# A change to a kernel

A Trainium2 kernel in Tile. Each change is traced through the code before it is run; then its result is given, and at the end why.

## The inputs

From the reference program:

~~~python
D_MODEL = 1024
BATCH = 1
SEQ = 512
DEPTH = 2
N_A_LAYERS = DEPTH // 2
N_B_LAYERS = DEPTH - N_A_LAYERS
EPS = 1e-6
EXPAND = 2
CONV_D = EXPAND * D_MODEL
CONV_WIDTH = 3
N_HEADS = 16
HEAD_DIM = D_MODEL // N_HEADS
N_KV_GROUPS = 4
HEADS_PER_GROUP = N_HEADS // N_KV_GROUPS
ATTN_D = N_HEADS * HEAD_DIM
KV_D = N_KV_GROUPS * HEAD_DIM
N_BRANCH = 3
N_KV_STREAMS = 6
ROT_DIM = HEAD_DIM // 4
ROPE_THETA = 500000.0
CMP_BLOCK = 32
CMP_STRIDE = 16
CMP_R = CMP_BLOCK // CMP_STRIDE
CMP_HIDDEN = 4 * HEAD_DIM
SLC_BLOCK = 64
SLC_RATIO = SLC_BLOCK // CMP_STRIDE
N_SELECT = 16
N_LOCAL = 2
WINDOW = 512
Q_BLOCK = 64
FORCE_SCORE = 1e4
kernel_name = "yoco_shortconv_nsa_hybrid"
_drawn_inputs = setup_inputs
def setup_inputs(seed: int = 0) -> dict:
    key = jax.random.key(seed)
    ks = jax.random.split(key, 20)
    f = jnp.float32
    nrm = lambda k, shape, s: jax.random.normal(k, shape, f) * s
    gain = lambda k, shape: 1.0 + 0.01 * jax.random.normal(k, shape, f)
    b_in_cols = ATTN_D + N_HEADS * N_BRANCH + ATTN_D
    return {
        "x": jax.random.normal(ks[0], (BATCH, SEQ, D_MODEL), f),
        "a_norm": gain(ks[1], (N_A_LAYERS, D_MODEL)),
        "a_w_in": nrm(ks[2], (N_A_LAYERS, D_MODEL, 4 * CONV_D), D_MODEL ** -0.5),
        "a_conv_w": nrm(ks[3], (N_A_LAYERS, CONV_WIDTH, CONV_D), CONV_WIDTH ** -0.5),
        "a_w_out": nrm(ks[4], (N_A_LAYERS, CONV_D, D_MODEL), CONV_D ** -0.5),
        "kv_norm": gain(ks[5], (D_MODEL,)),
        "w_kv": nrm(ks[6], (D_MODEL, N_KV_STREAMS * KV_D), D_MODEL ** -0.5),
        "cmp_pos_k": nrm(ks[7], (CMP_BLOCK, HEAD_DIM), 0.1),
        "cmp_w1_k": nrm(ks[8], (CMP_BLOCK * HEAD_DIM, CMP_HIDDEN), (CMP_BLOCK * HEAD_DIM) ** -0.5),
        "cmp_w2_k": nrm(ks[9], (CMP_HIDDEN, HEAD_DIM), CMP_HIDDEN ** -0.5),
        "cmp_pos_v": nrm(ks[10], (CMP_BLOCK, HEAD_DIM), 0.1),
        "cmp_w1_v": nrm(ks[11], (CMP_BLOCK * HEAD_DIM, CMP_HIDDEN), (CMP_BLOCK * HEAD_DIM) ** -0.5),
        "cmp_w2_v": nrm(ks[12], (CMP_HIDDEN, HEAD_DIM), CMP_HIDDEN ** -0.5),
        "b_norm": gain(ks[13], (N_B_LAYERS, D_MODEL)),
        "b_w_in": nrm(ks[14], (N_B_LAYERS, D_MODEL, b_in_cols), D_MODEL ** -0.5),
        "b_w_out": nrm(ks[15], (N_B_LAYERS, ATTN_D, D_MODEL), ATTN_D ** -0.5),
        "final_norm": gain(ks[16], (D_MODEL,)),
    }
def setup_inputs(seed=0):
    import zlib
    import numpy as np
    out = dict(_drawn_inputs(seed))
    spreads = {}
    factors = {'a_norm': 5.101,
     'kv_norm': 64.0,
     'cmp_pos_k': 46.581,
     'cmp_pos_v': 82.17,
     'b_norm': 64.0,
     'final_norm': 187.011}
    for name, (base, spread) in spreads.items():
        noise = np.random.default_rng([zlib.crc32(name.encode()), seed]).standard_normal(out[name].shape)
        drawn = base * np.exp(spread * noise) if base else spread * noise
        out[name] = __import__('jax').numpy.asarray(drawn.astype(out[name].dtype))
    for name, factor in factors.items():
        out[name] = (out[name] * factor).astype(out[name].dtype)
    return out
~~~

## The kernel

This version passes the check below. Parts that the changes do not touch are left out, as marked.

~~~python
from contextlib import ExitStack
import numpy as np
import concourse.bass as bass
import concourse.tile as tile
from concourse import mybir
from concourse._compat import with_exitstack
F32 = mybir.dt.float32
F32R = mybir.dt.float32r
AF = mybir.ActivationFunctionType
OP = mybir.AluOpType
AX = mybir.AxisListType
T, D = 512, 1024
NT, KC = T // 128, D // 128
CD = 2048
NCT = CD // 128
H, G, HD = 16, 4, 64
EPS = 1e-6
BIG = 3e38
C_ID, C_C, C_S, C_CB, C_C1, C_KEEP = 0, 128, 640, 1152, 1280, 1408
C_PM, C_CM, C_END = 1408, 1536, 1664
S_KV, S_B, S_CONV, S_POS = 0, 8, 16, 64
S_A = 96
S_END = 104
NRAW = 3
HP = 30
F0, F1, N0, N1, B0, B1, B2, B3, X0, X1 = -0.011, 0.093, 0.747, 1.016, 0.256, 0.385, 0.175, 1.118, 0.332, -0.006
SC = 3
NQ = (3, 2, 1)
PB = (2, 3, 1, 2)
ORDER = "kkvvkkakbakvvkvcvbdvcvd"
Q0, Z0, Q1, Z1 = 3, 1, 7, 3
A0, A1 = 5, 46
def f(ap):
    return ap.bitcast(F32)
@with_exitstack
def trunk_kernel(
    ctx: ExitStack,
    tc: tile.TileContext,
    x: bass.AP,
    a_w_in: bass.AP,
    a_w_out: bass.AP,
    w_kv: bass.AP,
    w1k: bass.AP,
    w1v: bass.AP,
    w2k: bass.AP,
    w2v: bass.AP,
# ... lines 47 to 52 left out
):
    nc = tc.nc
    pe, act, dve, pool = nc.tensor, nc.scalar, nc.vector, nc.gpsimd
    PSUM = bass.MemoryType.PSUM
    def sb(name, bufs, side="left", stack=ctx):
        return stack.enter_context(tc.tile_pool(name=name, bufs=bufs, side=side, reuse_waits="tile"))
    def ps(name, stack):
        return stack.enter_context(tc.tile_pool(name=name, bufs=1, space=PSUM, reuse_waits="tile"))
# ... lines 61 to 63 left out
    x2 = keep.tile([128, NT, D], F32, name="x2")
    hh = keep.tile([128, KC, T], F32R, name="hh")
    hl = keep.tile([128, KC, T], F32R, name="hl")
    cs = keep.tile([128, C_KEEP], F32, name="cs")
    sm = keep.tile([128, S_END], F32, name="sm")
    eps = keep.tile([128, 1], F32, name="eps")
    stat = keep.tile([128, 16], F32, name="stat")
    causal = keep.tile([128, T], F32, name="causal")
    perm = keep.tile([128, 128], F32R, name="perm")
    bq = keep.tile([128, KC], F32, name="bq")
# ... lines 74 to 77 left out
    act.activation(stat[:, 15:16], eps, AF.Sqrt)
    def row_units(w, c0, a=KC, b=128, r0=0):
        return w[r0:r0 + a * 128, c0:c0 + b].rearrange("(a p) b -> p a b", p=128)
    class Stream:
        def __init__(self):
            self.units, self.tiles, self.raws, self.at, self.ld = [], [], [], 0, 0
        def add(self, src, a, b, gain=None, pool_=None, tag="w", lo=None, parts=1):
            self.units.append((src, a, b, gain, pool_, tag, lo or dve, parts))
        def add_ready(self, src, a, b):
            self.units.append((src, a, b))
        def load(self, upto):
            while self.ld < min(upto, len(self.units)):
# ... lines 90 to 95 left out
                r = rawp.tile([128, a, b], F32, name="raw", padded_shape=[128, a, 1024 // a])
# ... lines 97 to 100 left out
        def split(self, upto):
            while self.at < min(upto, len(self.units)):
                self.load(self.at + 1)
                if len(self.units[self.at]) == 3:
                    src, a, b = self.units[self.at]
                    h = wp.tile([128, a, b], F32R, name="wh")
                    l = wp.tile([128, a, b], F32R, name="wl")
# ... lines 108 to 115 left out
                h = q.tile([128, a, b], F32R, name=tag + "h")
                l = q.tile([128, a, b], F32R, name=tag + "l")
# ... lines 118 to 126 left out
        def split_in_parts(self):
            _, a, b, _, _, _, _, parts = self.units[self.at]
            r = self.raws[self.at]
            h = wp.tile([128, a, b], F32R, name="wh")
            l = wp.tile([128, a, b], F32R, name="wl")
            self.tiles.append((h, l))
            self.at += 1
            w = a // parts
            def part(i):
                c = slice(i * w, i * w + w)
                pin(dve.tensor_copy(h[:, c], r[:, c]))
                pin(pool.tensor_sub(l[:, c], r[:, c], f(h[:, c])))
            return part
        def get(self, i, ahead=2):
            self.load(i + ahead + NRAW)
            self.split(i + 1 + ahead)
            return self.tiles[i]
    pin = tc.keep_in_program_order
    def mm3(o, terms, pin=lambda ins: ins):
        n = 3 * len(terms)
        i = 0
        for (ah, al), (bh, bl) in terms:
            for a, b in ((ah, bh), (ah, bl), (al, bh)):
                pin(pe.matmul(o, lhsT=a, rhs=b, start=(i == 0), stop=(i == n - 1)))
                i += 1
    def proj(psum, w):
        wh, wl = w
        mm3(psum, [((wh[:, k, :], wl[:, k, :]), (hh[:, k, :], hl[:, k, :])) for k in range(KC)])
    def rstd(t):
        act.activation(stat[:, 4 + t:5 + t], stat[:, t:t + 1], AF.Sqrt, bias=eps, scale=1.0 / D)
        dve.reciprocal(stat[:, 8 + t:9 + t], stat[:, 4 + t:5 + t])
        return stat[:, 8 + t:9 + t]
    def to_columns(xn, t, psum):
        for half in range(2):
            p = psum.tile([128, 4, 128], F32, name="mm")
            for k in range(4):
                pe.transpose(p[:, k, :], xn[:, (half * 4 + k) * 128:(half * 4 + k + 1) * 128], ident)
            dst = (slice(None), slice(half * 4, half * 4 + 4), slice(t * 128, (t + 1) * 128))
            act.activation(hh[dst], p, AF.Copy)
            dve.tensor_sub(hl[dst], p, f(hh[dst]))
    ws = Stream()
    kd = ctx.enter_context(tc.tile_pool(name="kd", bufs=1, space=bass.MemoryType.DRAM))
    k_dram = kd.tile([2, 2, G * HD, T], F32, name="k_dram")
    NB = 6 * G
    wd = kd.tile([NB, 128, 2, 1024], F32, name="w_dram")
    ready = {}
    class Ahead:
        def __init__(self):
            self.units, self.slots, self.at, self.out = [], {}, 0, 0
        def add(self, key, src, a, b, gain=None):
            ready[key] = (wd[len(self.units)], a, b)
            self.units.append((src, a, b, gain))
        def load(self, n):
            if n < len(self.units):
                src, a, b, _ = self.units[n]
                r = vwp.tile([128, 2, a, b], F32, name=("vh0", "vl0", "vh1", "vl1")[n % 4])
                with tc.issue_after(ws.last.ins):
                    nc.sync.dma_start(r[:, 1], src)
                self.slots[n] = r
        def tick(self):
            n = self.at
            if n == 0:
                self.load(0)
                self.load(1)
            self.load(n + 2)
            if n < len(self.units):
                _, a, b, gain = self.units[n]
                r = self.slots[n]
                if gain is not None:
                    pool.tensor_mul(r[:, 1], r[:, 1], gain[:, :, None].to_broadcast([128, a, b]))
                act.activation(r[:, 0].bitcast(F32R), r[:, 1], AF.Copy)
                dve.tensor_sub(r[:, 1].bitcast(F32R), r[:, 1], r[:, 0])
            if 0 < n <= len(self.units):
                nc.sync.dma_start(wd[n - 1], self.slots.pop(n - 1).rearrange("p s a b -> p s (a b)"))
            self.at += 1
        def upto(self, share):
            while self.at < share * (len(self.units) + 1):
                self.tick()
    vw_stack = ExitStack()
    vwp = sb("vw", 1, "right", vw_stack)
    ps_stack = ExitStack()
    psum = ps_stack.enter_context(tc.tile_pool(name="ps_a", bufs=8, space=PSUM, reuse_waits="tile"))
# ... lines 209 to 213 left out
    if True:
# ... lines 215 to 230 left out
        def load_x(t):
            nc.sync.dma_start(x2[:, t, :], x[t * 128:(t + 1) * 128, :])
# ... lines 233 to 239 left out
        for _ in range(4):
            p = psum.tile([128, 512], F32, name="mm")
            pe.matmul(p[:, :T - 128], lhsT=causal[:, :128], rhs=causal[:, :T - 128], start=True, stop=True)
        def norm_tile(t):
            xn = ap_.tile([128, D], F32, name="xn")
            act.activation(xn, x2[:, t, :], AF.Square, accum_out=stat[:, t:t + 1])
            dve.tensor_scalar(xn, x2[:, t, :], rstd(t), None, op0=OP.mult)
            return xn
        early = {}
        def early_half(half, m):
            c = slice(half * 256, half * 256 + 256)
            if half == 0:
                early[m] = psum.tile([128, T], F32, name="mm")
            wh, wl = ws.tiles[index["in", m, 0]]
            mm3(early[m][:, c], [((wh[:, k, :], wl[:, k, :]), (hh[:, k, c], hl[:, k, c])) for k in range(KC)], pin)
        def first_norm(t):
            xn = ap_.tile([128, D], F32, name="xn")
            pin(act.activation(xn, x2[:, t, :], AF.Square, accum_out=stat[:, t:t + 1]))
            pin(act.activation(stat[:, 4 + t:5 + t], stat[:, t:t + 1], AF.Sqrt, bias=eps, scale=1.0 / D))
            pin(dve.reciprocal(stat[:, 8 + t:9 + t], stat[:, 4 + t:5 + t]))
            pin(dve.tensor_scalar(xn, x2[:, t, :], stat[:, 8 + t:9 + t], None, op0=OP.mult))
            return xn
        def to_columns_scaled(xns, half, between=lambda k: None):
            ps_ = [psum.tile([128, 2, 256], F32, name="mm") for _ in range(KC // 2)]
# ... lines 264 to 289 left out
        pm = rawp.tile([128, C_END - C_KEEP], F32, name="raw", padded_shape=[128, 1024])
# ... lines 291 to 296 left out
        def conv_tile(c):
            w = [sm[:, S_CONV + 3 * c + k:S_CONV + 3 * c + k + 1] for k in range(3)]
            for m in (1, 2, 3, 0):
                if c == 0 and m in early:
                    p = early[m]
                else:
                    p = psum.tile([128, T], F32, name="mm")
                    proj(p, ws.get(index["in", m, c]))
                if m == 1:
                    cc = tp_.tile([128, T], F32, name="cc")
                    act.activation(cc, p, AF.Copy)
                elif m == 2:
                    vp = tp_.tile([128, T + 2], F32, name="vp")
                    pool.memset(vp[:, 0:2], 0.0)
                    dve.tensor_mul(vp[:, 2:], p, cc)
                    cv = tp_.tile([128, T], F32, name="cv")
# ... lines 313 to 315 left out
                elif m == 3:
                    sz = tp_.tile([128, T], F32, name="sz")
                    act.activation(sz, p, AF.Silu)
                else:
                    dve.tensor_mul(cv, p, cv)
                    dve.tensor_mul(cv, cv, sz)
                    yh = ap_.tile([128, T], F32R, name="yh", bufs=5)
                    yl = ap_.tile([128, T], F32R, name="yl", bufs=5)
                    act.activation(yh, cv, AF.Copy)
                    dve.tensor_sub(yl, cv, f(yh))
                    ys[c] = (yh, yl)
                yield
        def out_tile(i, t):
            w = [ws.get(index["out", c]) for c in (2 * i, 2 * i + 1)]
            for d in range(2):
                p = psum.tile([128, 512], F32, name="mm")
# ... lines 332 to 341 left out
        def v_unit(s, c0s):
            n = sum(w for _, _, w, _ in c0s)
            h = vwp.tile([128, KC, n], F32R, name=f"vh{s}")
            l = vwp.tile([128, KC, n], F32R, name=f"vl{s}")
            at = 0
            for src, c0, w, gain in c0s:
                r = rawp.tile([128, KC, w], F32, name="raw", padded_shape=[128, KC, 128])
                nc.sync.dma_start(r, row_units(src, c0, KC, w))
                pool.tensor_mul(r, r, gain[:, :, None].to_broadcast([128, KC, w]))
                act.activation(h[:, :, at:at + w], r, AF.Copy)
                dve.tensor_sub(l[:, :, at:at + w], r, f(h[:, :, at:at + w]))
                at += w
            vw[s] = (h, l)
        gkv, gb = sm[:, S_KV:S_KV + KC], sm[:, S_B:S_B + KC]
        ah = Ahead()
        for g in range(G):
            for j in range(2):
                ah.add(("q", g, j), row_units(b_w_in, g * 256 + j * 128), KC, 128, bq)
                ah.add(("z", g, j), row_units(b_w_in, 1072 + g * 256 + j * 128), KC, 128, gb)
                ah.add(("o", g, j), b_w_out[(2 * g + j) * 128:(2 * g + j + 1) * 128, :].rearrange("p (a b) -> p a b", a=1), 1, 1024)
        seen = 0
        for i in range(NCT // 2):
            n = 0
            if i == NCT // 2 - 2:
                v_unit(0, [(w_kv, 768, 128, gkv), (w_kv, 896, 128, gkv)])
                v_unit(1, [(w_kv, 1280, 128, gkv), (w_kv, 1408, 128, gkv), (b_w_in, 1024, 48, gb)])
            for c in (2 * i, 2 * i + 1):
                for _ in conv_tile(c):
                    n += 1
                    seen += 1
                    ah.upto(min(1.0, max(0.0, (seen - A0) / (A1 - A0))))
                    if seen == 4:
                        start_stack.close()
# ... lines 375 to 379 left out
    vt = kvp.tile([128, NT, 2, G, 128], F32R, name="vt")
    gates = kvp.tile([128, NT, 48], F32, name="gates")
    bs = Stream()
    bi = {}
    def add(key, *a, **k):
        bi[key] = len(bs.units)
        bs.add(*a, **k)
    def add_c(st, j):
        add(("c" + st, j), row_units(w_kv, (0 if st == "k" else 256) + j * 128), KC, 128, gkv)
    def add_w1(st, j):
        add(("w1" + st, j), row_units(w1k if st == "k" else w1v, 0, 4, 256, j * 512), 4, 256)
    def add_rk(s, j):
        add(("rk", s, j), row_units(w_kv, 512 + 512 * s + j * 128), KC, 128, gkv)
    for i, st in enumerate(ORDER):
        n = ORDER[:i].count(st)
        if st in "kv":
            if n in (0, 1):
                add_c(st, n)
            elif n in (3, 4):
# ... lines 399 to 402 left out
    def add_b(k, g):
        for j in range(2):
            bi[k, g, j] = len(bs.units)
            bs.add_ready(*ready[k, g, j])
    add_b("q", 0)
    for g in range(G):
# ... lines 409 to 414 left out
    def rope(p, psum, nb, tmp, hi, lo, eng=dve):
        sw = psum.tile([128, T], F32, name="mm", bufs=nb)
        pe.matmul(sw, lhsT=perm, rhs=hi, start=True, stop=False)
        pe.matmul(sw, lhsT=perm, rhs=lo, start=False, stop=True)
        t1 = tmp.tile([128, T], F32, name="t1")
        t2 = tmp.tile([128, T], F32, name="t2")
        dve.tensor_mul(t1, p, cs[:, C_C:C_C + T])
        dve.tensor_mul(t2, sw, cs[:, C_S:C_S + T])
        eng.tensor_add(t1, t1, t2)
        return t1
    def v_tile(t):
        ts_ = slice(t * 128, (t + 1) * 128)
        for s in range(2):
            wh, wl = vw[s]
            n = 256 + 48 * s
            p = psum.tile([128, 512], F32, name="mm")
            mm3(p[:, :n], [((hh[:, k, ts_], hl[:, k, ts_]), (wh[:, k, :], wl[:, k, :])) for k in range(KC)])
            pv = p[:, :256].rearrange("p (g d) -> p g d", g=G)
            act.activation(vt[:, t, s, :, 0:HD], pv, AF.Copy)
            dve.tensor_sub(vt[:, t, s, :, HD:], pv, f(vt[:, t, s, :, 0:HD]))
            if s == 1:
                act.activation(gates[:, t, :], p[:, 256:304], AF.Copy)
    last = NCT // 2 - 1
    xns = {}
    for t in range(NT):
# ... lines 440 to 443 left out
        xns[t] = norm_tile(t)
    bs.load(2)
    v_tile(0)
    to_columns(xns[2], 2, psum)
# ... lines 448 to 454 left out
    kc = kvp2.tile([128, G, 2, 64], F32R, name="kc")
    vc = kvp2.tile([128, 2, G, 128], F32R, name="vc")
    b_stack = ExitStack()
    bp = sb("b", 1, "right", b_stack)
    dve.memset(f(kc), 0.0)
    dve.memset(f(vc), 0.0)
    def compress(st):
        im = bp.tile([128, 16, 128], F32, name="im", bufs=2)
        imv = im.rearrange("p m (g n) -> p m g n", g=G)
        pool.memset(imv[:, :, :, 31:32], 0.0)
        for j in range(2):
            p = psum.tile([128, T], F32, name="mm")
            proj(p, bs.get(bi["c" + st, j]))
            kt = bp.tile([128, 2, T // 2], F32, name="kt", bufs=2)
            halves = p.rearrange("p (u l) -> p l u", l=2)
            for gh in range(2):
                for lp in range(2):
                    act.activation(kt[lp * 64:lp * 64 + 64, gh], halves[gh * 64:gh * 64 + 64, lp], AF.Copy)
            kv_ = kt.rearrange("p g (n m) -> p m g n", m=8)
            for mh in range(2):
                pos0 = S_POS + (0 if st == "k" else 16) + mh * 8
                pos = sm[:, pos0:pos0 + 8, None, None].to_broadcast([128, 8, 2, 31])
                dve.tensor_add(imv[:, mh * 8:mh * 8 + 8, 2 * j:2 * j + 2, 0:31], kv_[:, :, :, mh:mh + 31], pos)
            yield
        imh = bp.tile([128, 16, 128], F32R, name="imh", bufs=2)
        iml = bp.tile([128, 16, 128], F32R, name="iml", bufs=2)
        for q in range(2):
            act.activation(imh[:, 8 * q:8 * q + 8], im[:, 8 * q:8 * q + 8], AF.Copy)
            dve.tensor_sub(iml[:, 8 * q:8 * q + 8], im[:, 8 * q:8 * q + 8], f(imh[:, 8 * q:8 * q + 8]))
        w2r = bp.tile([128, 2, HD], F32, name="w2r")
        nc.scalar.dma_start(w2r, (w2k if st == "k" else w2v).rearrange("(a p) b -> p a b", p=128))
        w2h = bp.tile([128, 2, 2, HD], F32R, name="w2h", bufs=2)
        w2l = bp.tile([128, 2, 2, HD], F32R, name="w2l", bufs=2)
        src = w2r[:, :, None, :].to_broadcast([128, 2, 2, HD])
        act.activation(w2h, src, AF.Copy)
        dve.tensor_sub(w2l, src, f(w2h))
        yield
        p = psum.tile([128, 512], F32, name="mm")
        for j in range(4):
            wh, wl = bs.get(bi["w1" + st, j])
            for m in range(4):
                i0 = 4 * j + m
                for i, (a, b) in enumerate(((imh, wh), (imh, wl), (iml, wh))):
                    pe.matmul(p[:, :256], lhsT=a[:, i0, :], rhs=b[:, m, :], start=(i0 == 0 and i == 0), stop=(i0 == 15 and i == 2))
            if j == 1:
                yield
        hid = bp.tile([128, 256], F32, name="hid")
        act.activation(hid, p[:, :256], AF.Gelu_apprx_tanh)
        yield
        pt = psum.tile([128, 2, 128], F32, name="mm", padded_shape=[128, 4, 128])
        for j in range(2):
            pe.transpose(pt[:, j, :], hid[:, j * 128:(j + 1) * 128], ident)
        hth = bp.tile([128, 2, 128], F32R, name="hth")
        htl = bp.tile([128, 2, 128], F32R, name="htl")
        act.activation(hth, pt, AF.Copy)
        dve.tensor_sub(htl, pt, f(hth))
        if st == "k":
            yield
            p = psum.tile([128, 128], F32, name="mm", padded_shape=[128, 512])
            mm3(p, [((w2h[:, j].rearrange("p r d -> p (r d)"), w2l[:, j].rearrange("p r d -> p (r d)")), (hth[:, j, :], htl[:, j, :])) for j in range(2)])
            pg = p.rearrange("p (g n) -> p g n", g=G)
            for r in range(2):
                rows = slice(64 * r, 64 * r + 64)
                cols = slice(32 * r, 32 * r + 32)
                act.activation(kc[rows, :, 0, cols], pg[rows], AF.Copy)
                dve.tensor_sub(kc[rows, :, 1, cols], pg[rows], f(kc[rows, :, 0, cols]))
        else:
            yield
            p = psum.tile([HD, 128], F32, name="mm", padded_shape=[128, 512])
            mm3(p, [((w2h[:, j, 0, :], w2l[:, j, 0, :]), (hth[:, j, :], htl[:, j, :])) for j in range(2)])
            vT = bp.tile([HD, G, 4, 32], F32, name="vT")
            act.activation(vT, p.rearrange("p (g n) -> p g n", g=G)[:, :, None, :].to_broadcast([HD, G, 4, 32]), AF.Copy)
            yield
            p = psum.tile([128, G, HD], F32, name="mm", padded_shape=[128, 8, HD])
# ... lines 529 to 535 left out
    def rope_keys(s, j):
        p = psum.tile([128, T], F32, name="mm")
        proj(p, bs.get(bi["rk", s, j]))
        hi = bp.tile([128, T], F32R, name="khi", bufs=2)
        lo = bp.tile([128, T], F32R, name="klo", bufs=2)
# ... lines 541 to 544 left out
        hi = bp.tile([128, T], F32R, name="rhi", bufs=2)
        lo = bp.tile([128, T], F32R, name="rlo", bufs=2)
# ... lines 547 to 552 left out
    for i, st in enumerate("abcd"):
# ... lines 554 to 556 left out
    for st in ORDER:
# ... lines 558 to 561 left out
    psum = ps("ps_c", ctx)
    K = {}
    def load_k(g):
        K[g] = []
        for i, nm in enumerate(("kh", "kl")):
            k = cp.tile([128, 2, T], F32R, name=nm, bufs=2)
            for r in range(2):
                nc.gpsimd.dma_start(k[64 * r:64 * r + 64], k_dram[:, i, g * HD:(g + 1) * HD].rearrange("s p t -> p s t").bitcast(F32R))
            K[g].append(k)
    QS, PC, SZ, Y = {}, {}, {}, {}
    def q_group(g):
        mb, m1 = (cs[:, c:c + 128].rearrange("p (t n) -> p t n", t=NT)[:, :, None, :].to_broadcast([128, NT, w_, 32])
                  for c, w_ in ((C_CB, 2), (C_C1, 4)))
        e = cp.tile([128, T], F32, name="e").rearrange("p (t h n) -> p t h n", t=NT, h=4)
        for j in range(2):
            p = psum.tile([128, T], F32, name="mm", bufs=PB[3])
# ... lines 578 to 585 left out
            hi = cp.tile([128, T], F32R, name="qhi")
            lo = cp.tile([128, T], F32R, name="qlo")
# ... lines 588 to 591 left out
            sc = psum.tile([128, NT, 2, 64], F32, name="mm", bufs=PB[3])
# ... lines 593 to 601 left out
            for h2 in range(2):
                q = cp.tile([128, T], F32R, name="qs", bufs=6)
# ... lines 604 to 608 left out
        st = cp.tile([128, 3, 16], F32, name="cst")
        dve.tensor_reduce(st[:, 0], ef, axis=AX.X, op=OP.min)
        pool.tensor_sub(ef, st[:, 0, :, None].to_broadcast([128, 16, 32]), ef)
        yield
        yield
        act.activation(e, e, AF.Exp)
        pool.tensor_mul(e, e, m1)
        yield
        yield
        dve.tensor_reduce(st[:, 1], ef, axis=AX.X, op=OP.add)
        dve.tensor_scalar(st[:, 1], st[:, 1], 1e-30, None, op0=OP.max)
        dve.reciprocal(st[:, 2], st[:, 1])
        gv = gates.rearrange("p t (h b) -> p t h b", b=3)[:, :, 4 * g:4 * g + 4, 0]
        dve.tensor_mul(st[:, 2].rearrange("p (t h) -> p t h", t=NT), st[:, 2].rearrange("p (t h) -> p t h", t=NT), gv)
        pool.tensor_mul(ef, ef, st[:, 2, :, None].to_broadcast([128, 16, 32]))
        yield
        pc = cp.tile([128, NT, 4, 2, 32], F32R, name="pc", bufs=1)
        act.activation(pc[:, :, :, 0, :], e, AF.Copy)
        dve.tensor_sub(pc[:, :, :, 1, :], e, f(pc[:, :, :, 0, :]))
        PC[g] = pc
        yield
    def z_group(g):
        z = cp.tile([128, 2, T], F32, name="sz")
        for j in range(2):
            p = psum.tile([128, T], F32, name="mm", bufs=PB[3])
            wh, wl = bs.get(bi["z", g, j])
            n = 0
            for k in range(KC):
                for a, b in ((wh, hh), (wh, hl), (wl, hh)):
                    pe.matmul(p, lhsT=a[:, k, :], rhs=b[:, k, :], start=(n == 0), stop=(n == 23))
                    n += 1
                if k % 2 == 1:
                    if k == KC - 1:
                        act.activation(z[:, j, :], p, AF.Tanh, scale=0.5)
                    yield
            dve.scalar_tensor_tensor(z[:, j, :], z[:, j, :], 1.0, p, op0=OP.add, op1=OP.mult)
            SZ[g] = z
        yield
    def out_group(g, t, parts=((0, 512), (512, 512)), after=lambda c: None):
        w = [bs.get(bi["o", g, j], ahead=1) for j in range(2)]
        yh, yl = Y[g]
        for c0, cn in parts:
            p = psum.tile([128, 512], F32, name="mm", bufs=PB[3])
            n = 0
            c = slice(c0, c0 + cn)
            for j in range(2):
                ts_ = slice(t * 128, (t + 1) * 128)
                wh, wl = (a[:, 0, c] for a in w[j])
                for a, b in ((yh, wh), (yh, wl), (yl, wh)):
                    pe.matmul(p[:, :cn], lhsT=a[:, j, ts_], rhs=b, start=(n == 0), stop=(n == 5))
                    n += 1
            dve.tensor_add(x2[:, t, c], p[:, :cn], x2[:, t, c])
            after(c)
            yield
    def scaled(t, dma):
        xn = rawp.tile([128, D], F32, name="raw")
        act.activation(xn, x2[:, t, :], AF.Square, accum_out=stat[:, t:t + 1])
        rstd(t)
        for c in (slice(0, 512), slice(512, D)):
            dve.scalar_tensor_tensor(xn[:, c], x2[:, t, c], stat[:, 8 + t:9 + t], gf[:, c], op0=OP.mult, op1=OP.mult)
            dma.dma_start(out[t * 128:(t + 1) * 128, c], xn[:, c])
    def last_rows(t, parts, ends):
        xn = f(wp.tile([128, KC, 128], F32R, name="wh" if t else "wl").rearrange("p a b -> p (a b)"))
        s = cp.tile([128, 8], F32, name="fin", bufs=2)
        done = []
        def piece(c):
            k, n = len(done), c.stop - c.start
            done.append(c)
            junk = cp.tile([128, T], F32, name="P", bufs=8)
            act.activation(junk[:, :n], x2[:, t, c], AF.Square, accum_out=s[:, k:k + 1])
            fn = AF.Sqrt if len(done) == len(parts) else AF.Identity
            act.activation(s[:, 3 + k:4 + k], s[:, k:k + 1], fn, bias=s[:, 2 + k:3 + k] if k else eps, scale=1.0 / D)
            dve.tensor_mul(xn[:, c], x2[:, t, c], gf[:, c])
        drain(out_group(G - 1, t, parts=parts, after=piece))
        k = 2 + len(parts)
        dve.reciprocal(s[:, 7:8], s[:, k:k + 1])
        for c, eng, dma in ends:
            if eng is act:
                act.activation(xn[:, c], xn[:, c], AF.Copy, scale=s[:, 7:8])
            else:
                dve.tensor_scalar(xn[:, c], xn[:, c], s[:, 7:8], None, op0=OP.mult)
            dma.dma_start(out[t * 128:(t + 1) * 128, c], xn[:, c])
    exps, subs = [], []
    def flush(q):
        while q:
            q.pop(0)()
    class Step:
        def __init__(self, g, qi):
            self.g, self.qi, self.n = g, qi, (qi + 1) * 128
            self.P = {}
            self.st = cp.tile([128, 3, 8], F32, name="st", bufs=2)
        def front(self, h, s):
            g, qi, n = self.g, self.qi, self.n
            q = QS[4 * g + h][:, qi * 128:(qi + 1) * 128]
            p = psum.tile([128, T], F32, name="s", bufs=PB[0])
            pe.matmul(p[:, :n], lhsT=q, rhs=K[g][0][:, s, :n], start=True, stop=False)
            pe.matmul(p[:, :n], lhsT=q, rhs=K[g][1][:, s, :n], start=False, stop=True)
            i = 2 * h + s
            if qi % 2:
                P = cp.tile([128, T], F32, name="P", bufs=8)
            else:
                P = cp.tile([128, 384], F32, name="Pb", bufs=8)
            self.P[h, s] = P
            dve.tensor_tensor_reduce(P[:, :n], p[:, :n], causal[:, T - n:], 1.0, BIG, OP.add, OP.min, self.st[:, 0, i:i + 1])
            exps.append(lambda: act.activation(
                P[:, :n], P[:, :n], AF.Exp, bias=self.st[:, 0, i:i + 1], scale=-1.0, accum_out=self.st[:, 1, i:i + 1]))
        def norm(self, h0):
            g, qi, n = self.g, self.qi, self.n
            c = slice(2 * h0, 2 * h0 + 4)
            dve.reciprocal(self.st[:, 2, c], self.st[:, 1, c])
            gv = gates[:, qi].rearrange("p (h b) -> p h b", b=3)[:, 4 * g + h0:4 * g + h0 + 2, 1:3]
            rv = self.st[:, 2, c].rearrange("p (h b) -> p h b", b=2)
            dve.tensor_mul(rv, rv, gv)
            for s in range(2):
                for h in (h0, h0 + 1):
                    P = self.P[h, s]
# ... lines 725 to 729 left out
        def back(self):
            g, qi = self.g, self.qi
            O = psum.tile([128, 512], F32, name="o", bufs=PB[2])
            first = True
            pend = None
            def pv(x, first):
                (ph, pl), kt, s = x
                w = vt[:, kt, s, g, :]
                pe.matmul(O, lhsT=w, rhs=ph, start=first, stop=False)
                pe.matmul(O, lhsT=w, rhs=pl, start=False, stop=False)
            for s in range(2):
                for kt in range(qi + 1):
                    flush(subs)
                    p = psum.tile([128, 4, 128], F32, name="pt", bufs=PB[1])
                    for h in range(4):
                        pe.transpose(p[:, h, :], self.P[h, s][:, kt * 128:(kt + 1) * 128], ident)
                    ph = cp.tile([128, 4, 128], F32R, name="ph", bufs=2)
                    pl = cp.tile([128, 4, 128], F32R, name="pl", bufs=2)
# ... lines 748 to 756 left out
            p = psum.tile([128, 2, 128], F32, name="pt", bufs=PB[1], padded_shape=[128, 4, 128])
            for j in range(2):
                pe.transpose(p[:, j, :], f(PC[g][:, qi, 2 * j:2 * j + 2].rearrange("p h a n -> p (h a n)")), ident)
            pct = cp.tile([128, 2, 128], F32R, name="pct", bufs=1)
            act.activation(pct, p, AF.Copy)
            pv(pend, first)
            yield
            Ov = O.rearrange("p (a b t) -> p a b t", a=2, b=2)
            for b in range(2):
                pe.matmul(Ov[:, :, b, :], lhsT=vc[:, b, g, :], rhs=pct, start=False, stop=(b == 1))
            tmp = cp.tile([64, 2, 2, 128], F32, name="t2")
            act.activation(tmp, Ov[64:128], AF.Copy)
            o = cp.tile([128, 2, 128], F32, name="om")
            for b in range(2):
                dve.tensor_add(o[64 * b:64 * b + 64], Ov[0:64, :, b, :], tmp[:, :, b, :])
            qs_ = slice(qi * 128, (qi + 1) * 128)
            dve.tensor_mul(o, o, SZ[g][:, :, qs_])
            if g not in Y:
                Y[g] = (cp.tile([128, 2, T], F32R, name="yh"), cp.tile([128, 2, T], F32R, name="yl"))
            yh, yl = Y[g]
            act.activation(yh[:, :, qs_], o, AF.Copy)
            (dve if qi or g == G - 1 else pool).tensor_sub(yl[:, :, qs_], o, f(yh[:, :, qs_]))
            yield
    def chain(*gens):
        for x_ in gens:
            yield from x_
    def drain(gen):
        for _ in gen:
            pass
# ... lines 786 to 792 left out
    for _ in range(Q1):
        next(q_gen)
    for _ in range(Z1):
        next(z_gen)
    drain(q_gen)
    gf = None
    TAIL = [(G - 2, 3), (G - 2, 2), (G - 2, 1), (G - 2, 0), (G - 1, 3), (G - 1, 2), (G - 1, 1), (G - 1, 0)]
    prev = None
    steps = [(g, qi) for g in range(G) for qi in (3, 2, 1, 0)]
    for g, qi in steps:
        if qi == 3:
            if g + 1 < G:
                load_k(g + 1)
            fill, nf = (z_group(g), 9) if g else (z_gen, 9 - Z0 - Z1)
        elif g == G - 1:
            at, n_ = sum(NQ[:2 - qi]), NQ[2 - qi]
            fill, nf = chain(*(out_group(*TAIL[k]) for k in range(at, at + n_))), 2 * n_
            if qi == 1:
                gf = rawp.tile([128, D], F32, name="raw")
                nc.sync.dma_start(gf, bass.AP(tensor=final_norm.tensor, offset=final_norm.offset, ap=[[0, 128], [1, D]]))
        elif qi == 2 and g > 0:
            fill, nf = chain(*(out_group(g - 1, t) for t in (3, 2, 1, 0))), 8
        elif g + 1 < G:
            if qi == 1:
                q_gen = q_group(g + 1)
            fill, nf = q_gen, {2: 0, 1: 9, 0: 10}[qi]
        st = Step(g, qi)
        back = prev.back() if prev else iter(())
        nb = 2 * (prev.qi + 1) + 2 if prev else 0
        todo = [(F0 + F1 * k, "f", k) for k in range(8)]
        todo += [(N0, "n", 0), (N1, "n", 2)]
        b0, b1 = (B0, B1) if qi == 3 else (B2, B3)
        todo += [(b0 + (b1 - b0) * (j + 0.5) / nb, "b", j) for j in range(nb)]
        todo += [(X1 + (j + X0) / nf, "x", j) for j in range(nf)]
        for _, what, j in sorted(todo):
            if what != "x":
                with tc.high_priority(offset=HP):
# ... lines 830 to 836 left out
                    elif what == "b":
                        next(back, None)
            else:
                next(fill, None)
                flush(subs)
        drain(back)
        if qi == 3:
            drain(fill)
            if g > 0:
                drain(q_gen)
        if g == G - 1:
            drain(fill)
        prev = st
    back = prev.back()
    with tc.high_priority(offset=HP):
        act.activation(stat[:, 15:16], prev.st[:, 1, 7:8], AF.Sqrt)
        drain(back)
    assert sum(NQ) == 6
    lo, hi = slice(0, 512), slice(512, D)
    scaled(3, nc.sync)
    scaled(2, nc.sync)
    with tc.high_priority(offset=HP):
        last_rows(1, ((0, 512), (512, 512)), ((slice(0, D), dve, nc.sync),))
        last_rows(0, ((0, 512), (512, 256), (768, 256)), ((lo, act, nc.scalar), (hi, dve, nc.sync)))
def _constants():
    c = np.zeros((128, C_END), np.float32)
    c[:, C_ID:C_ID + 128] = np.eye(128)
    inv = (500000.0 ** (-np.arange(0, 16, 2) / 16.0)).astype(np.float32)
    ang = (np.arange(T, dtype=np.float32)[:, None] * inv[None, :]).astype(np.float64)
    cos, sin = np.cos(ang).T, np.sin(ang).T
    c[:, C_C:C_C + T] = 1.0
    for r in (0, 64):
        for i in range(8):
            c[r + i + 8, C_PM + r + i] = 1.0
            c[r + i, C_PM + r + i + 8] = 1.0
        c[r:r + 8, C_C:C_C + T] = cos
        c[r + 8:r + 16, C_C:C_C + T] = cos
        c[r:r + 8, C_S:C_S + T] = -sin
        c[r + 8:r + 16, C_S:C_S + T] = sin
    p = np.arange(128)
    c[:, C_CM:C_CM + 128] = np.where(p[None, :] > p[:, None], BIG, 0.0)
    for t in range(NT):
        for n in range(32):
            ok = (16 * n + 31 <= t * 128 + p) & (n < 31)
            c[:, C_CB + 32 * t + n] = np.where(ok, 0.0, BIG)
            c[:, C_C1 + 32 * t + n] = np.where(ok, 1.0, 0.0)
    return c
def kernel(**inputs):
    import concourse.bacc as _bacc
    from concourse.bass_utils import run_bass_kernel_spmd as _run
    a = {k: np.asarray(v) for k, v in inputs.items()}
    def cols(v):
        return v.reshape(-1, 128).T
    def pos(v):
        p = v.reshape(16, 2, HD).transpose(1, 2, 0)
        return [p.reshape(128, 16)]
    conv = a["a_conv_w"].reshape(3, NCT, 128).transpose(2, 1, 0).reshape(128, 48)
    small = np.concatenate([cols(a["kv_norm"]), cols(a["b_norm"]), conv] + pos(a["cmp_pos_k"]) + pos(a["cmp_pos_v"]) + [cols(a["a_norm"])], axis=1)
    arrays = {
        "x": a["x"].reshape(T, D),
        "a_w_in": a["a_w_in"].reshape(D, 4 * CD),
        "a_w_out": a["a_w_out"].reshape(CD, D),
        "w_kv": a["w_kv"],
        "w1k": a["cmp_w1_k"],
        "w1v": a["cmp_w1_v"],
        "w2k": a["cmp_w2_k"],
        "w2v": a["cmp_w2_v"],
        "b_w_in": a["b_w_in"].reshape(D, 2096),
        "b_w_out": a["b_w_out"].reshape(D, D),
        "final_norm": a["final_norm"].reshape(1, D),
        "small": small,
        "cst": _constants(),
    }
    nc = _bacc.Bacc("TRN2", target_bir_lowering=False, num_devices=1)
    ins, args = {}, []
    for name, v in arrays.items():
        v = np.ascontiguousarray(v)
        ins[f"in_{name}_dram"] = v
        args.append(nc.dram_tensor(f"in_{name}_dram", v.shape, mybir.dt.from_np(v.dtype), kind="ExternalInput").ap())
    o = nc.dram_tensor("out_0_dram", (T, D), F32, kind="ExternalOutput").ap()
    with tile.TileContext(nc) as tc:
        trunk_kernel(tc, *args, o)
    r = _run(nc, [ins], core_ids=[0])
    return r.results[0]["out_0_dram"].reshape(1, T, D)
~~~

## The check

Each version is built for the chip and then run in the instruction-level simulator with its race detector on. The run must end, and the outputs must be finite and agree with the reference within bounds. A version can fail by a data race, a semaphore race, a deadlock, NaN or inf, wrong values, a read of memory that it has not written, or a refusal by the build. The simulator fills memory that was never written with NaN and refuses most reads of bytes that still belong to an earlier tile. Tile gives a tile its slot at its first write; tiles of one tag take their slots in the order in which the code first writes them, while other ready work may be reordered; a deadlock over slots is found when the kernel is built. The race detector takes semaphore waits and drains, with what follows from them, as order. Queue order serves between TensorE's matmuls and transposes, except in the row-tile case below; on another engine it does not order a compute instruction's write after an earlier compute instruction's read, whatever the distance. It also counts as data races, when nothing orders them, two engines on one PSUM bank and 32-partition quadrant, reads included; two matmuls from different row tiles of one tiling mode into one bank and quadrant; and two Pool instructions in which different Q7 cores both read or both write the same 16 partitions, the cores being counted from each operand's start partition. A wait on an engine's compute instruction covers its earlier compute instructions. Most reads of SBUF or PSUM bytes last written under another tensor's name are refused, padding included.

## Change 1, to the kernel above

~~~diff
--- before.py
+++ after.py
@@ -19,17 +19,17 @@
 C_ID, C_C, C_S, C_CB, C_C1, C_KEEP = 0, 128, 640, 1152, 1280, 1408
 C_PM, C_CM, C_END = 1408, 1536, 1664
 S_KV, S_B, S_CONV, S_POS = 0, 8, 16, 64
-S_A = 96
-S_END = 104
+S_A = 128
+S_END = 136
 NRAW = 3
 HP = 30
 F0, F1, N0, N1, B0, B1, B2, B3, X0, X1 = -0.011, 0.093, 0.747, 1.016, 0.256, 0.385, 0.175, 1.118, 0.332, -0.006
 SC = 3
-NQ = (3, 2, 1)
 PB = (2, 3, 1, 2)
 ORDER = "kkvvkkakbakvvkvcvbdvcvd"
 Q0, Z0, Q1, Z1 = 3, 1, 7, 3
 A0, A1 = 5, 46
+KV_AHEAD = False
 def f(ap):
     return ap.bitcast(F32)
 @with_exitstack
@@ -167,7 +167,7 @@
     ws = Stream()
     kd = ctx.enter_context(tc.tile_pool(name="kd", bufs=1, space=bass.MemoryType.DRAM))
     k_dram = kd.tile([2, 2, G * HD, T], F32, name="k_dram")
-    NB = 6 * G
+    NB = 6 * G + 16
     wd = kd.tile([NB, 128, 2, 1024], F32, name="w_dram")
     ready = {}
     class Ahead:
@@ -354,6 +354,15 @@
             vw[s] = (h, l)
         gkv, gb = sm[:, S_KV:S_KV + KC], sm[:, S_B:S_B + KC]
         ah = Ahead()
+        if KV_AHEAD:
+            for st, w1, c0 in (("k", w1k, 0), ("v", w1v, 256)):
+                for j in range(2):
+                    ah.add(("c" + st, j), row_units(w_kv, c0 + j * 128), KC, 128, gkv)
+                for j in range(4):
+                    ah.add(("w1" + st, j), row_units(w1, 0, 4, 256, j * 512), 4, 256)
+            for s in range(2):
+                for j in range(2):
+                    ah.add(("rk", s, j), row_units(w_kv, 512 + 512 * s + j * 128), KC, 128, gkv)
         for g in range(G):
             for j in range(2):
                 ah.add(("q", g, j), row_units(b_w_in, g * 256 + j * 128), KC, 128, bq)
@@ -384,12 +393,18 @@
     def add(key, *a, **k):
         bi[key] = len(bs.units)
         bs.add(*a, **k)
+    def ready_or(key, *a):
+        if key in ready:
+            bi[key] = len(bs.units)
+            bs.add_ready(*ready[key])
+        else:
+            add(key, *a)
     def add_c(st, j):
-        add(("c" + st, j), row_units(w_kv, (0 if st == "k" else 256) + j * 128), KC, 128, gkv)
+        ready_or(("c" + st, j), row_units(w_kv, (0 if st == "k" else 256) + j * 128), KC, 128, gkv)
     def add_w1(st, j):
-        add(("w1" + st, j), row_units(w1k if st == "k" else w1v, 0, 4, 256, j * 512), 4, 256)
+        ready_or(("w1" + st, j), row_units(w1k if st == "k" else w1v, 0, 4, 256, j * 512), 4, 256)
     def add_rk(s, j):
-        add(("rk", s, j), row_units(w_kv, 512 + 512 * s + j * 128), KC, 128, gkv)
+        ready_or(("rk", s, j), row_units(w_kv, 512 + 512 * s + j * 128), KC, 128, gkv)
     for i, st in enumerate(ORDER):
         n = ORDER[:i].count(st)
         if st in "kv":
@@ -465,16 +480,20 @@
         for j in range(2):
             p = psum.tile([128, T], F32, name="mm")
             proj(p, bs.get(bi["c" + st, j]))
-            kt = bp.tile([128, 2, T // 2], F32, name="kt", bufs=2)
-            halves = p.rearrange("p (u l) -> p l u", l=2)
+            kt = bp.tile([128, T], F32, name="kt", bufs=2)
+            act.activation(kt, p, AF.Copy)
+            kv_ = kt.rearrange("p (n m l) -> p m l n", m=8, l=2)
             for gh in range(2):
                 for lp in range(2):
-                    act.activation(kt[lp * 64:lp * 64 + 64, gh], halves[gh * 64:gh * 64 + 64, lp], AF.Copy)
-            kv_ = kt.rearrange("p g (n m) -> p m g n", m=8)
-            for mh in range(2):
-                pos0 = S_POS + (0 if st == "k" else 16) + mh * 8
-                pos = sm[:, pos0:pos0 + 8, None, None].to_broadcast([128, 8, 2, 31])
-                dve.tensor_add(imv[:, mh * 8:mh * 8 + 8, 2 * j:2 * j + 2, 0:31], kv_[:, :, :, mh:mh + 31], pos)
+                    a = gh * 64
+                    pos0 = S_POS + (0 if st == "k" else 32) + (0 if gh == lp else 16)
+                    for mh in range(2):
+                        pos = sm[a:a + 64, pos0 + mh * 8:pos0 + mh * 8 + 8, None].to_broadcast([64, 8, 31])
+                        (dve if mh else pool).tensor_add(
+                            imv[lp * 64:lp * 64 + 64, mh * 8:mh * 8 + 8, 2 * j + gh, 0:31],
+                            kv_[a:a + 64, :, lp, mh:mh + 31],
+                            pos,
+                        )
             yield
         imh = bp.tile([128, 16, 128], F32R, name="imh", bufs=2)
         iml = bp.tile([128, 16, 128], F32R, name="iml", bufs=2)
@@ -644,22 +663,27 @@
             dve.scalar_tensor_tensor(z[:, j, :], z[:, j, :], 1.0, p, op0=OP.add, op1=OP.mult)
             SZ[g] = z
         yield
-    def out_group(g, t, parts=((0, 512), (512, 512)), after=lambda c: None):
-        w = [bs.get(bi["o", g, j], ahead=1) for j in range(2)]
-        yh, yl = Y[g]
+    def out_rows(gs, t, parts=((0, 512), (512, 512)), after=lambda c: None, tag="mm", bufs=PB[3]):
+        w = {g: [bs.get(bi["o", g, j], ahead=1) for j in range(2)] for g in gs}
+        ts_ = slice(t * 128, (t + 1) * 128)
         for c0, cn in parts:
-            p = psum.tile([128, 512], F32, name="mm", bufs=PB[3])
+            p = psum.tile([128, 512], F32, name=tag, bufs=bufs)
+            c = slice(c0, c0 + cn)
             n = 0
-            c = slice(c0, c0 + cn)
-            for j in range(2):
-                ts_ = slice(t * 128, (t + 1) * 128)
-                wh, wl = (a[:, 0, c] for a in w[j])
-                for a, b in ((yh, wh), (yh, wl), (yl, wh)):
-                    pe.matmul(p[:, :cn], lhsT=a[:, j, ts_], rhs=b, start=(n == 0), stop=(n == 5))
-                    n += 1
+            for g in gs:
+                yh, yl = Y[g]
+                for j in range(2):
+                    wh, wl = (a[:, 0, c] for a in w[g][j])
+                    for a, b in ((yh, wh), (yh, wl), (yl, wh)):
+                        pe.matmul(p[:, :cn], lhsT=a[:, j, ts_], rhs=b, start=(n == 0), stop=(n == 6 * len(gs) - 1))
+                        n += 1
+                if g != gs[-1]:
+                    yield
             dve.tensor_add(x2[:, t, c], p[:, :cn], x2[:, t, c])
             after(c)
             yield
+    def out_group(g, t):
+        yield from out_rows((g,), t)
     def scaled(t, dma):
         xn = rawp.tile([128, D], F32, name="raw")
         act.activation(xn, x2[:, t, :], AF.Square, accum_out=stat[:, t:t + 1])
@@ -667,7 +691,7 @@
         for c in (slice(0, 512), slice(512, D)):
             dve.scalar_tensor_tensor(xn[:, c], x2[:, t, c], stat[:, 8 + t:9 + t], gf[:, c], op0=OP.mult, op1=OP.mult)
             dma.dma_start(out[t * 128:(t + 1) * 128, c], xn[:, c])
-    def last_rows(t, parts, ends):
+    def last_rows(t, parts, ends, tag, bufs):
         xn = f(wp.tile([128, KC, 128], F32R, name="wh" if t else "wl").rearrange("p a b -> p (a b)"))
         s = cp.tile([128, 8], F32, name="fin", bufs=2)
         done = []
@@ -679,7 +703,7 @@
             fn = AF.Sqrt if len(done) == len(parts) else AF.Identity
             act.activation(s[:, 3 + k:4 + k], s[:, k:k + 1], fn, bias=s[:, 2 + k:3 + k] if k else eps, scale=1.0 / D)
             dve.tensor_mul(xn[:, c], x2[:, t, c], gf[:, c])
-        drain(out_group(G - 1, t, parts=parts, after=piece))
+        drain(out_rows((G - 1,), t, parts, piece, tag, bufs))
         k = 2 + len(parts)
         dve.reciprocal(s[:, 7:8], s[:, k:k + 1])
         for c, eng, dma in ends:
@@ -796,7 +820,7 @@
         next(z_gen)
     drain(q_gen)
     gf = None
-    TAIL = [(G - 2, 3), (G - 2, 2), (G - 2, 1), (G - 2, 0), (G - 1, 3), (G - 1, 2), (G - 1, 1), (G - 1, 0)]
+    TAIL = {2: ((G - 2,), 3, (G - 2,), 2, (G - 2,), 1), 1: ((G - 2,), 0, (G - 1,), 3), 0: ((G - 1,), 2)}
     prev = None
     steps = [(g, qi) for g in range(G) for qi in (3, 2, 1, 0)]
     for g, qi in steps:
@@ -805,8 +829,8 @@
                 load_k(g + 1)
             fill, nf = (z_group(g), 9) if g else (z_gen, 9 - Z0 - Z1)
         elif g == G - 1:
-            at, n_ = sum(NQ[:2 - qi]), NQ[2 - qi]
-            fill, nf = chain(*(out_group(*TAIL[k]) for k in range(at, at + n_))), 2 * n_
+            a = TAIL[qi]
+            fill, nf = chain(*(out_rows(*a[k:k + 2]) for k in range(0, len(a), 2))), len(a)
             if qi == 1:
                 gf = rawp.tile([128, D], F32, name="raw")
                 nc.sync.dma_start(gf, bass.AP(tensor=final_norm.tensor, offset=final_norm.offset, ap=[[0, 128], [1, D]]))
@@ -851,13 +875,12 @@
     with tc.high_priority(offset=HP):
         act.activation(stat[:, 15:16], prev.st[:, 1, 7:8], AF.Sqrt)
         drain(back)
-    assert sum(NQ) == 6
     lo, hi = slice(0, 512), slice(512, D)
     scaled(3, nc.sync)
     scaled(2, nc.sync)
     with tc.high_priority(offset=HP):
-        last_rows(1, ((0, 512), (512, 512)), ((slice(0, D), dve, nc.sync),))
-        last_rows(0, ((0, 512), (512, 256), (768, 256)), ((lo, act, nc.scalar), (hi, dve, nc.sync)))
+        last_rows(1, ((0, 512), (512, 512)), ((slice(0, D), act, nc.scalar),), "mm", PB[3])
+        last_rows(0, ((0, 512), (512, 256), (768, 256)), ((lo, act, nc.scalar), (hi, dve, nc.sync)), "pt", PB[1])
 def _constants():
     c = np.zeros((128, C_END), np.float32)
     c[:, C_ID:C_ID + 128] = np.eye(128)
@@ -889,7 +912,7 @@
         return v.reshape(-1, 128).T
     def pos(v):
         p = v.reshape(16, 2, HD).transpose(1, 2, 0)
-        return [p.reshape(128, 16)]
+        return [p.reshape(128, 16), p[::-1].reshape(128, 16)]
     conv = a["a_conv_w"].reshape(3, NCT, 128).transpose(2, 1, 0).reshape(128, 48)
     small = np.concatenate([cols(a["kv_norm"]), cols(a["b_norm"]), conv] + pos(a["cmp_pos_k"]) + pos(a["cmp_pos_v"]) + [cols(a["a_norm"])], axis=1)
     arrays = {
~~~

### Trace

1. The diff in order.
- Constants: `S_A` goes from 96 to 128, `S_END` from 104 to 136, `NQ` is dropped, `KV_AHEAD = False` is new.
- DRAM: `NB` goes from 24 to 40 rows of `wd`.
- `Ahead`: sixteen extra units, guarded by `KV_AHEAD`.
- `ready_or` wraps the three unit adders.
- `compress`: `kt` becomes `[128, T]`, one ACT copy replaces four, and eight 64-partition adds per `j`, split between Pool and DVE, replace two 128-partition DVE adds.
- `out_group` becomes `out_rows`, with a PSUM tag and bufs as arguments.
- `last_rows` takes a tag: row 1 on "mm", row 0 on "pt". Row 1's scaling moves to ACT and its store to the scalar queue.
- `TAIL` becomes a dictionary.
- Host: `pos` returns two arrays per stream.

2. Width of `small`. It is 8 + 8 + 48 = 64 columns, then four pos arrays of 16 give 128, then 8 columns of `a_norm` give 136. This matches `S_A = 128` and `S_END = 136`. `sm` grows by 128 bytes per partition. The load of `sm` is in left-out lines, so no claim is made about its form.

3. `KV_AHEAD` and `ready_or`. With the flag false, `ready` holds only keys ("q"/"z"/"o", g, j). Keys such as ("ck", 0) or ("rk", 0, 0) are absent, so `add(key, *a)` runs with the former arguments. `wd[len(self.units)]` still runs over rows 0 to 23; rows 24 to 39 are neither written nor read. This part is inert.

4. Does the new pos indexing select the right bias? `p` has shape (2, 64, 16), so row 64·l + d holds position parity l. The second array has the halves exchanged. For `gh == lp`, rows 64·gh of the plain array hold parity gh = lp. For `gh != lp`, rows 64·gh of the flipped array hold parity 1 − gh = lp. Stream "v" starts at 64 + 32 = 96, and its flipped copy at 112 ends at 128. Correct.

5. Does the gather of `kt` match the old one? Token = 16n + 2m + l, with m=8 and l=2, so n=32. `kv_[a:a + 64, :, lp, mh:mh + 31]` is [64, 8, 31]. The output `imv[lp*64.., mh*8.., 2*j + gh, 0:31]` is [64, 8, 31], and `pos` is the same. For mh = 1, m = 7, lp = 1 the source is token 16(n+1) + 15 and the target is row 15, upper half: position 31 of the block. Values agree. Over j, gh and lp, every element of columns 0 to 30 is written once, and column 31 by the memset.

6. Operand rules for these adds. Both SBUF inputs start at partition `a`, in the same quadrant, so the hang condition the Trainium skill gives for two VectorE inputs is not met. None of the Pool operands is in PSUM: ACT first moves `p` into `kt`. `kt` is 2 KiB per partition, as before. Tile orders the readers of `kt` after that ACT write.

7. Are the Pool adds ordered against other Pool instructions? Here cores count. The Pool share is mh = 0, in the order (gh, lp) = (0,0), (0,1), (1,0), (1,1). Counting cores from each operand's start:
- (0,0): reads 0–63 and writes 0–63 with cores 0–3.
- (0,1): reads 0–63, writes 64–127 with cores 0–3.
- (1,0): reads 64–127 with cores 0–3, writes 0–63.
- (1,1): reads and writes 64–127 with cores 0–3.
Among themselves they agree: partition 64 is always core 0.

8. Against full-width Pool instructions they do not agree. `pool.memset(imv[:, :, :, 31:32], 0.0)` covers 128 partitions, so core 4 writes partitions 64–79. The add (0,1) writes 64–79 with core 0. The same holds for the 128-partition `pool.tensor_sub(l[:, c], r[:, c], f(h[:, c]))` in the weight stream: core 4 reads and writes 64–79, while (1,0) and (1,1) read 64–79 with core 0. The rule of the check names different cores both reading or both writing the same 16 partitions, on two Pool instructions that nothing orders.

9. Does something order memset before add (0,1)? The add waits for the ACT copy of `p`, which waits for `proj`, which waits for the weight split. Nothing in that chain consumes the memset: it touches column 31, the adds touch 0:31. Within that chain, only a Pool instruction later in the queue than the memset, on which the chain waits, would cover it. `bs.get(..., ahead=2)` normally splits weights ahead, and the exact split line is left out, so this pair may or may not be covered.

10. Does something order an add before the next full-width Pool instruction? That instruction has other tiles as operands: raw weights, a gain multiply, or the next stream's memset. A gain multiply's wait for data is on the DMA of its raw tile, which does not need to wait for the Pool add. The consumer of the add is the ACT copy into `imh`, and a following weight split has no need of it. The "c" units of both streams come first in `ORDER`, ahead of the "w1" and "rk" units, and the gain multiplies of later units are such neighbours. The Trainium skill's GPSIMD page says consecutive Pool instructions are not a barrier between the Q7 cores, so queue order does not close it. The bytes of the two instructions differ, and a dependency taken from tile overlap would add no wait. The rule as worded speaks of partitions, with reads against reads included, so disjoint bytes do not remove it.

11. The removed code had no such thing: its adds were on DVE, and the printed Pool compute instructions start at partition 0 over 128 partitions. The partition shift formerly lay in four ACT copies.

12. `out_rows`. With one group, `n` runs 0 to 5 and `stop` falls at 6·1 − 1 = 5, and `g != gs[-1]` never yields. Two yields per row, as before. `TAIL[2]` has six entries: rows 3, 2, 1 of group 2, nf = 6. `TAIL[1]`: row 0 of group 2 and row 3 of group 3, nf = 4; `Y[3]` row 3 is written by `back` in the step qi = 2. `TAIL[0]`: row 2 of group 3, written in the step qi = 1. The order equals the old one.

13. The tail tags. Banks: "s" 2, "pt" 3, "o" 1, "mm" 2, together 8. A `[128, 512]` F32 tile in "pt" is one bank, the size of `[128, 4, 128]`. The last `back` has been drained when `last_rows(0)` takes "pt", so its earlier tiles have all their readers traced. Row 1's ACT scaling takes `s[:, 7:8]` after the reciprocal and stores to the same rows. Clean.

14. Weighing. Indices, values, shapes and slots hold. The open fault is the 64-partition Pool adds at a base of 64, mixed with 128-partition Pool instructions with no wait found between them. It depends on neighbours partly left out, but many pairs occur. A data race is the likely first report; a pass remains possible if the waits happen to cover every pair, or the detector counts only shared bytes.

Verdict before the run: it fails with a data race (chance of passing: 30 in 100).

### Result

The version passed the check. It also gave the right result on a Trainium2 chip.

## Why change 1 passed

A near version deadlocked:

~~~text
DeadlockException: Deadlock detected!
Tile wh_7023 (needed by I-7025, InstDMACopy from kernel.py::109) is waiting for a slot of tag 'wh' (without tag= or offset=, a tile's tag is its name) of pool 'w' (bufs=3); all of that tag's slots are held by wh_6655, wh_6754, wh_6818.
Tile wl_7024 (needed by I-7026, InstDMACopy from kernel.py::109) is waiting for a slot of tag 'wl' (without tag= or offset=, a tile's tag is its name) of pool 'w' (bufs=3); all of that tag's slots are held by wl_6656, wl_6755, wl_6819.
[cut]
~~~

From that version to this one:

~~~diff
--- before.py
+++ after.py
@@ -821,6 +821,5 @@
     drain(q_gen)
     gf = None
-    both = (G - 2, G - 1)
-    TAIL = {2: ((G - 2,), 1, (G - 2,), 0), 1: (both, 3), 0: (both, 2)}
+    TAIL = {2: ((G - 2,), 3, (G - 2,), 2, (G - 2,), 1), 1: ((G - 2,), 0, (G - 1,), 3), 0: ((G - 1,), 2)}
     prev = None
     steps = [(g, qi) for g in range(G) for qi in (3, 2, 1, 0)]
@@ -832,5 +831,5 @@
         elif g == G - 1:
             a = TAIL[qi]
-            fill, nf = chain(*(out_rows(*a[k:k + 2]) for k in range(0, len(a), 2))), 4
+            fill, nf = chain(*(out_rows(*a[k:k + 2]) for k in range(0, len(a), 2))), len(a)
             if qi == 1:
                 gf = rawp.tile([128, D], F32, name="raw")
~~~

The place most easily broken is the weight ring of the tail. `out_rows` collects `w = {g: [bs.get(bi["o", g, j], ahead=1) for j in range(2)] for g in gs}`, two `wh` and two `wl` tiles per group, and both column parts read them. The message gives pool 'w' three slots per tag.

The near version used `both = (G - 2, G - 1)` for rows 3 and 2. One call then needs four `wh` and four `wl` tiles. Row 2's call reads group 2's weights again, and it needs an "mm" slot; row 3's two parts hold both until their group 3 matmuls have run, so no group 2 tile can be released before the fourth tile arrives. The message fits: `wh_7023` waits, and `wh_6655`, `wh_6754` and `wh_6818` hold every slot; `wl` likewise. That these are likely the two "o" tiles of group 2 and the first of group 3 comes from the code; the message prints no keys.

This version's `TAIL = {2: ((G - 2,), 3, (G - 2,), 2, (G - 2,), 1), 1: ((G - 2,), 0, (G - 1,), 3), 0: ((G - 1,), 2)}` gives each call one group. Two tiles plus one ahead make three. Row 0 of group 2 is that group's last reader and comes before group 3's row 3, so a slot is released for group 3's second tile. The message shows the slots held; that a slot is held until its tile's readers finish is Tile's rule for releases.

The trace in hindsight. Steps 8 to 10 led to the wrong forecast. Step 10's "disjoint bytes do not remove it" follows the check's wording; its fault is to forecast a reported race from shared groups of 16 partitions, though no printed pair was shown to be unordered. Step 8 also takes the Pool subtraction of `split_in_parts` for a neighbour of the adds: `lo or dve` makes DVE the default for the low part and the printed adders of `bs` pass no `lo`, so nothing printed puts that Pool subtraction beside them. Recounting bytes shows that `pool.memset(imv[:, :, :, 31:32], 0.0)` and the adds into `0:31` share none, and the four adds agree on the core for each partition, as step 7 found. The weight subtractions use other tiles. The check's rule counts partitions and not bytes, so as it is worded the pass means that waits ordered such pairs; the run does not show which waits. The hazard of different cores is real on trn2.

Step 12 checked row order and the matmul counts, and step 13 PSUM slots. Neither counted `wh` and `wl` in `out_rows`, the real risk, although the `w = {g: ...}` line and `ahead=1` were printed. Step 10 also omits a consumer: the DVE subtraction into `iml` reads `im` too, so a Pool instruction that waits on a later DVE instruction is ordered after the Pool adds.

To carry over. When a helper is generalised to hold weights of several groups at once, count the tiles live per tag, the prefetched one included, against `bufs`, and find the last reader that frees each slot. For Pool operands at shifted start partitions, show an actual missing wait before forecasting a race.
